# A change to a kernel

A Trainium2 kernel in raw Bass. Each change is traced through the code before it is run; then its result is given, and at the end why.

## The inputs

From the reference program:

~~~python
D_MODEL = 1024
BATCH = 1
SEQ = 1024
DEPTH = 1
DEC_BATCH = 8
DEC_SEQ = 4
PAST_LEN = 4096
PAGE_SIZE = 128
N_Q_HEADS = 8
N_KV_HEADS = 2
Q_PER_KV = N_Q_HEADS // N_KV_HEADS
HEAD_DIM = 64
ATTN_WIDTH = N_Q_HEADS * HEAD_DIM
KV_WIDTH = N_KV_HEADS * HEAD_DIM
CMP_BLOCK = 32
CMP_STRIDE = 16
CMP_RATIO = CMP_BLOCK // CMP_STRIDE
SLC_BLOCK = 64
N_SELECT = 16
WINDOW = 512
WIN_Q_BLOCK = 128
SLC_Q_BLOCK = 64
SSM_WIDTH = D_MODEL // 2
SSM_GROUP = 16
N_SSM_GROUPS = SSM_WIDTH // SSM_GROUP
SSM_STATE = 64
DT_MIN = 1e-3
DT_MAX = 1e-1
N_BUCKETS = 32
MAX_DISTANCE = 128
D_FF = 4 * D_MODEL
IN_SPLITS = (ATTN_WIDTH,) + (KV_WIDTH,) * 6 + (3 * N_Q_HEADS, SSM_WIDTH, D_MODEL, D_MODEL)
IN_WIDTH = sum(IN_SPLITS)
RMS_EPS = 1e-6
NEG_INF = -1e30
TINY = 1e-30
kernel_name = 'nsa_s5_parallel_hybrid_step'
~~~

The reference program's inputs, by name, type and shape:

~~~text
x_prompt: float32 [1, 1024, 1024]
x_sample: float32 [8, 4, 1024]
cache_k_cmp: float32 [1, 320, 128, 2, 64]
cache_v_cmp: float32 [1, 320, 128, 2, 64]
cache_k_slc: float32 [1, 320, 128, 2, 64]
cache_v_slc: float32 [1, 320, 128, 2, 64]
cache_k_win: float32 [1, 8, 512, 2, 64]
cache_v_win: float32 [1, 8, 512, 2, 64]
state_ssm_re: float32 [1, 8, 32, 64]
state_ssm_im: float32 [1, 8, 32, 64]
page_table: int32 [8, 32]
c_prompt: float32 [1, 1024]
c_sample: float32 [8, 1024]
rel_bias: float32 [32, 8]
w_ada: float32 [1, 1024, 6144]
b_ada: float32 [1, 6144]
g_norm_mix: float32 [1, 1024]
g_norm_mlp: float32 [1, 1024]
w_in: float32 [1, 1024, 3864]
cmp_pe: float32 [1, 2, 32, 64]
cmp_w1: float32 [1, 2, 32, 64, 64]
cmp_b1: float32 [1, 2, 64]
cmp_w2: float32 [1, 2, 64, 64]
ssm_lambda_re: float32 [1, 32, 64]
ssm_lambda_im: float32 [1, 32, 64]
ssm_log_dt: float32 [1, 32]
ssm_b_re: float32 [1, 32, 64, 16]
ssm_b_im: float32 [1, 32, 64, 16]
ssm_c_re: float32 [1, 32, 16, 64]
ssm_c_im: float32 [1, 32, 16, 64]
ssm_d: float32 [1, 512]
w_glu: float32 [1, 512, 512]
w_br_attn: float32 [1, 512, 1024]
w_br_ssm: float32 [1, 512, 1024]
w_out: float32 [1, 1024, 1024]
w_ff1: float32 [1, 1024, 4096]
w_ff2: float32 [1, 4096, 1024]
g_final: float32 [1024]
~~~

## The kernel

This version passes the check below. Parts that the changes do not touch are left out, as marked.

~~~python
from contextlib import ExitStack
import numpy as np
import concourse.bass as bass
from concourse import mybir
ALU = mybir.AluOpType
ACT = mybir.ActivationFunctionType
F32 = mybir.dt.float32
F32R = mybir.dt.float32r
I32 = mybir.dt.int32
U32 = mybir.dt.uint32
AXX = mybir.AxisListType.X
P = 128
D = 1024
KD = D // P
T = 1024
TB = T // P
NSEQ, TS = 8, 4
NS = NSEQ * TS
NT = T + NS
SL = NT // 3
HQ, G, R, HD = 8, 2, 4, 64
KVW = G * HD
PAST, PAGE = 4096, 128
NPAGE = PAST // PAGE
NPHYS = 5 * NSEQ * NPAGE // 4
CHK = 16
WIN = 512
# ... lines 28 to 46 left out
def load_wait(eng, sem, n):
    eng.wait_ge(sem, 16 * n)
# ... lines 49 to 53 left out
    def sem(name):
        taken.append(nc.alloc_semaphore(name=f"{name}_{stage}"))
        return taken[-1]
# ... lines 57 to 67 left out
def stage_inputs(nc, e):
    NBLK = ADA_EARLY // 4
    with ExitStack() as c:
        sb = lambda n, s, d=F32: c.enter_context(nc.sbuf_tensor(n, s, d))
        sem = stage_semaphores(nc, c, "in")
# ... lines 73 to 114 left out
        def _(act):
# ... lines 116 to 143 left out
            for k in range(KD // 2):
                act.activation(e.hT[:, k, 0:T], e.hT[:, k, 0:T], ACT.Identity, bias=e.mod[:, k, 0:1], scale=amp[:, k, 0:1]).then_inc(modulated, 1)
# ... lines 146 to 203 left out
        def _(dve):
# ... lines 205 to 239 left out
            for k in range(KD // 2, KD):
                dve.tensor_scalar(e.hT[:, k, 0:T], e.hT[:, k, 0:T], amp[:, k, 0:1], e.mod[:, k, 0:1], ALU.mult, ALU.add).then_inc(modulated, 1)
# ... lines 242 to 249 left out
def stage_ssm(nc, e):
# ... lines 251 to 253 left out
    with ExitStack() as c:
        sb = lambda n, s, d=F32: c.enter_context(nc.sbuf_tensor(n, s, d))
        sem = stage_semaphores(nc, c, "ssm")
# ... lines 257 to 264 left out
        big = sb("big", [P, 4 * NT])
# ... lines 266 to 391 left out
        def _(pe):
# ... lines 393 to 409 left out
            for i in range(LC + 1):
                if i >= 2:
                    pe.wait_ge(S["u_kept"], i - 1)
                for k in range(KD):
                    if i < LC:
                        mm = pe.matmul(bank[6 + i % 2], e.hT[:, k, 0:T].rearrange("p (c k) -> p c k", k=LC)[:, :, i], wu[:, k, :],
                                       start=(k == 0), stop=(k == KD - 1))
                        continue
                    for t in range(TS):
                        mm = pe.matmul(bank[6 + i % 2][32 * t:32 * t + NSEQ, :], e.hT[:, k, T:NT].rearrange("p (n t) -> p n t", t=TS)[:, :, t],
# ... lines 420 to 444 left out
            def inputs(half):
                for ci in range(2):
                    for jj in range(H8):
                        j = half * H8 + jj
# ... lines 449 to 556 left out
        def _(act):
# ... lines 558 to 615 left out
            for b in range(LC):
                act.wait_ge(S["z_turned"], b + 1)
                act.activation(zT[:, :, 0:T].rearrange("p q (c k) -> p q c k", k=LC)[:, :, :, b],
                               bank[6 + b % 2][:, :].rearrange("p (q c) -> p q c", q=4), ACT.Copy).then_inc(S["z_kept"], 1)
            act.wait_ge(S["z_turned"], LC + 1)
            for k in range(TS):
                ins = act.activation(zT[:, :, T:NT].rearrange("p q (n t) -> p q n t", t=TS)[:, :, :, k],
# ... lines 623 to 629 left out
        def _(dve):
# ... lines 631 to 733 left out
            for half in range(2):
                j0 = half * H8
                jj = slice(j0, j0 + H8)
                dve.wait_ge(S["g_turned"], 4 * half + 4)
# ... lines 738 to 741 left out
                dve.wait_ge(S["inputs_done"], half + 1)
# ... lines 743 to 755 left out
                if half:
# ... lines 757 to 769 left out
                dve.wait_ge(S["states_scanned"], half + 1)
# ... lines 771 to 789 left out
def table_steps(nc, e, sb, sem):
# ... lines 791 to 798 left out
    bias_table_loaded, masked_row_set, onehot_loaded, bias_products, line_kept, lines_stored, bias_tiles_loaded, cleared, near_bias_kept, cmp_weights_loaded, cmp_rows_loaded, pe_turned, cmp_bias_kept, cmp_bias_products, pages_loaded, row_index_step, queries_laid = (sem(n) for n in (
        "bias_table_loaded", "masked_row_set", "onehot_loaded", "bias_products", "line_kept", "lines_stored", "bias_tiles_loaded", "cleared", "near_bias_kept", "cmp_weights_loaded", "cmp_rows_loaded", "pe_turned", "cmp_bias_kept", "cmp_bias_products",
        "pages_loaded", "row_index_step", "queries_laid"))
    rb = nc.dram_tensor("bias_lines", (P, HQ, BW), F32, kind="Internal").ap()
    bank = e.bank
    line_ap = lambda off, ap: bass.AP(tensor=rb.tensor, offset=off, ap=ap)
    def loads(sp):
        sp.dma_start(tab[0:NB, :], e.rel_bias).then_inc(bias_table_loaded, 16)
        sp.dma_start(oh[:, :], e.onehot_in).then_inc(onehot_loaded, 16)
        for kv in range(2):
            sp.dma_start(perow[:, kv, :], e.cmp_pe[0, kv].rearrange("(a s) d -> a (s d)", s=2)).then_inc(cmp_rows_loaded, 16)
            sp.dma_start(b1row[:, kv, :], e.cmp_b1[:, kv, :]).then_inc(cmp_rows_loaded, 16)
        for kv in range(2):
            for j in range(2):
                sp.dma_start(e.w1T[:, kv, :, j, :], e.cmp_w1[0, kv, 16 * j:16 * j + 16].rearrange("(a s) d e -> (s d) a e", s=2))\
                  .then_inc(cmp_weights_loaded, 16)
            sp.dma_start(e.w2[:, kv, :], e.cmp_w2[0, kv]).then_inc(cmp_weights_loaded, 16)
        for sub in range(8):
            sp.dma_start(ptab[sub:P:8, :], bass.AP(tensor=e.page_table.tensor, offset=0, ap=[[1, 16], [16, 2 * NSEQ]]),
                         allow_slow_non_contiguous=True).then_inc(pages_loaded, 16)
    def store_line(sp, q):
        sp.wait_ge(line_kept, 1)
        sp.dma_start(rb[32 * q:32 * q + 32].rearrange("p h w -> h p w"), line[:, None, :].to_broadcast([HQ, 32, BW])).then_inc(lines_stored, 16)
    def spread(sp, m):
# ... lines 823 to 835 left out
    def loaded(sp):
        load_wait(sp, bias_tiles_loaded, 2 + 4 * 7)
        load_wait(sp, cmp_weights_loaded, 6)
    def clear(pool):
        pool.memset(e.bnew[:, :, :], NEG).then_inc(cleared, 1)
        pool.memset(e.qbd[:, :, :], 0.0).then_inc(cleared, 1)
    def queries(pool):
        pool.wait_ge(cleared, 2)
        for g in range(G):
            for r in range(R):
                a = (g * R + r) * TS
                ins = pool.tensor_copy(e.qbd[g * HD:(g + 1) * HD, :, a:a + TS],
                                       e.qT[g * HD:(g + 1) * HD, r, T:NT].rearrange("p (n t) -> p n t", t=TS))
                ins.then_inc(queries_laid, 1)
                pool.wait_ge(queries_laid, g * R + r + 1)
    def lines(pe):
# ... lines 852 to 860 left out
        for kv in range(2):
            mm = pe.transpose(bank[7][:, 256 + kv * 16:256 + kv * 16 + 16], perow[:, kv, :], e.ident[0:16, 0:16])
        mm.then_inc(pe_turned, 1)
    def compressor_bias(pe):
# ... lines 865 to 868 left out
        for kv in range(2):
            o = bank[6][0:HD, kv:kv + 1]
            for x in range(16):
                pe.matmul(o, e.w1T[:, kv, x % 8, x // 8, :], peT[:, kv, x:x + 1], start=(x == 0), stop=False)
            mm = pe.matmul(o, b1row[:, kv, :], e.ones[0:1, 0:1], start=False, stop=True)
        mm.then_inc(cmp_bias_products, 1)
    def near_bias(act):
# ... lines 876 to 878 left out
    def mask_row(dve):
        dve.memset(tab[NB:NB + 1, :], NEG).then_inc(masked_row_set, 1)
    def keep_line(dve):
# ... lines 882 to 885 left out
    def keep_compressor_bias(dve):
        dve.wait_ge(cmp_bias_products, 1)
        for kv in range(2):
            dve.tensor_copy(e.cbias[:, kv:kv + 1], bank[6][0:HD, kv:kv + 1]).then_inc(cmp_bias_kept, 1)
    def rows(dve):
        load_wait(dve, pages_loaded, 8)
        dve.tensor_copy(pf[:, :], ptab[:, :]).then_inc(row_index_step, 1)
        dve.wait_ge(row_index_step, 1)
# ... lines 894 to 914 stand in the diff
        h_hi, h_split, w_hi, w_split, products, kept, turned, rows_kept, values_laid, ones_set = (sem(n) for n in (
            "h_hi", "h_split", "w_hi", "w_split", "products", "kept", "turned", "rows_kept", "values_laid", "ones_set"))
        w_loaded = [sem(f"w_loaded{i}") for i in range(2)]
        rows_stored = [sem(f"rows_stored{i}") for i in range(2)]
        block = c.enter_context(nc.Block())
        win = e.w_in[0].rearrange("(k p) n -> p k n", p=P)
# ... lines 921 to 926 left out
        def loads_of(x):
            return sum(2 if NK <= y < NK + R else 1 for y in range(x % 2, x + 1, 2))
        @block.sync
        def _(sp):
            prompt_out = (e.p_k_cmp, e.p_v_cmp, e.p_k_slc, e.p_v_slc, e.p_k_win, e.p_v_win)
            sample_out = (e.s_k_cmp, e.s_v_cmp, e.s_k_slc, e.s_v_slc, e.s_k_win, e.s_v_win)
            for x in range(NX):
                if x >= 2:
                    sp.wait_ge(products, 3 * (x - 1))
                if NK <= x < NK + R:
                    for g in range(G):
                        a = Q0 + (g * R + x - NK) * HD
                        sp.dma_start(arena[:, x % 2, :, g * HD:(g + 1) * HD], win[:, :, a:a + HD]).then_inc(w_loaded[x % 2], 16)
                else:
                    a = KV0 + ROWS_OF[x] * KVW if x < NK else GN0
# ... lines 942 to 946 left out
                if 4 <= x < 4 + NK:
# ... lines 948 to 950 left out
                    first = 0 if i < 4 else TB - WIN // P
                    sp.dma_start(prompt_out[i][0, 0].rearrange("(b p) g d -> p b (g d)", p=P), rows[:, j % 2, first:TB, :]).then_inc(rows_stored[j % 2], 16)
                    if i < 4:
                        sp.dma_start(sample_out[i][0].rearrange("n t g d -> (n t) (g d)"), rows[0:NS, j % 2, TB, :]).then_inc(rows_stored[j % 2], 16)
                    else:
                        sp.dma_start(sample_out[i][0, :, WIN - TS:WIN].rearrange("n t g d -> n t (g d)"),
                                     rows[0:NS, j % 2, TB, :]).then_inc(rows_stored[j % 2], 16)
                if x >= 7:
                    t_spread(sp, x - 7)
            for i in range(2):
                load_wait(sp, rows_stored[i], NK)
            t_loaded(sp)
        @block.gpsimd
        def _(pool):
            t_clear(pool)
            pool.memset(e.vslc[:, :, HD:2 * HD], 1.0).then_inc(ones_set, 1)
            pool.memset(e.vwin[:, :, HD:2 * HD], 1.0).then_inc(ones_set, 1)
            for b, (j, dst) in enumerate(((1, e.vslc), (3, e.vwin))):
                pool.wait_ge(rows_kept, 3 * (j + 1))
                for g in range(G):
                    pool.tensor_copy(dst[:, :, 2 * g * HD:(2 * g + 1) * HD], rows[:, j % 2, 0:TB, g * HD:(g + 1) * HD]).then_inc(values_laid, 1)
# ... lines 972 to 977 stand in the diff
                if x == 2:
                    t_lines(pe)
                if x == 8:
                    t_compressor_bias(pe)
                pe.wait_ge(w_split, x + 1)
                for s in range(3):
# ... lines 984 to 990 left out
                if 1 <= x <= NK:
                    j = x - 1
                    pe.wait_ge(kept, 3 * (j + 1))
                    held = turn_in[:, j // 2, :] if j % 2 and j < 4 else turn_in[:, j % 2, :] if j >= 4 else e.kT[:, j // 2, :]
                    for b, (t0, t1) in enumerate(batches):
# ... lines 996 to 1001 left out
                        mm.then_inc(turned, 1)
        @block.scalar
        def _(act):
# ... lines 1005 to 1012 left out
            for x in range(NX):
                for s in range(3):
# ... lines 1015 to 1017 left out
                    if x >= NK + R:
                        ins = act.activation(e.gates[:, third(s)], src[0:3 * HQ, 0:SL], ACT.Sigmoid)
                    elif x >= NK:
                        ins = act.activation(e.qT[:, x - NK, third(s)], src[:, 0:SL], ACT.Copy, scale=HD ** -0.5)
                    elif x in (0, 2):
                        ins = act.activation(e.kT[:, x // 2, third(s)], src[:, 0:SL], ACT.Copy)
                    else:
                        if x >= 4:
                            act.wait_ge(turned, 3 * (2 * (x - 4) + 2))
                        ins = act.activation(turn_in[:, x // 2 if x < 4 else x % 2, third(s)], src[:, 0:SL], ACT.Copy)
# ... lines 1028 to 1033 left out
        def _(dve):
# ... lines 1035 to 1044 left out
            for x in range(1, NX):
                if x == 2:
                    t_keep_line(dve)
                if x == 3:
                    t_rows(dve)
                if x == 8:
                    t_keep_compressor_bias(dve)
                if x < NX - 1:
                    weights_lo(x + 1)
                if x <= NK:
                    j = x - 1
                    if j >= 2:
                        load_wait(dve, rows_stored[j % 2], 2 * (j // 2))
                        if j in (3, 5):
                            dve.wait_ge(values_laid, 3 * (j // 2))
                    for b, (t0, t1) in enumerate(batches):
                        n = valid(t0)
                        dve.wait_ge(turned, 3 * j + b + 1)
# ... lines 1063 to 1075 stand in the diff
        xlo = sb("x_lo", [P, 8, 512], F32R)
        low = sb("low", [HD, 512])
        hid = sb("hid", [HD, G, 256])
        w1hi = sb("w1_hi", [P, 2, 8, 2, HD], F32R)
        w1lo = nc.alloc_sbuf_tensor_at("w1_lo", [P, 2, 8, 2, HD], F32R, offset=e.at_w1)
        pages_landed = [sem(f"pages_landed{i}") for i in range(2)]
        prompt_rows_landed = [sem(f"prompt_rows_landed{i}") for i in range(2)]
        (w1_hi_set, w1_split, regrouped, turned, hi_kept, lo_kept, pairs_done, low_kept, sums_done, hidden_done, outputs_done, outputs_kept,
         hidden_cleared) = (sem(n) for n in (
            "w1_hi_set", "w1_split", "regrouped", "turned", "hi_kept", "lo_kept", "pairs_done", "low_kept", "sums_done", "hidden_done", "outputs_done",
            "outputs_kept", "hidden_cleared"))
        block = c.enter_context(nc.Block())
        bank = e.bank
        rows = [x.rearrange("a b (c s) g d -> (a b c) (s g d)", s=CHK) for x in (e.cache_k_cmp, e.cache_v_cmp)]
        by_group = lambda t: t.rearrange("p (g c) -> p g c", g=G)
# ... lines 1091 to 1096 stand in the diff
        def regrouping(i, half):
            return (byg[:, i % 2, half, :, :, :].rearrange("p g s d -> p s g d"),
                    raw[:, i % 2, half, :].rearrange("p (s g d) -> p s g d", g=G, d=HD))
# ... lines 1100 to 1128 stand in the diff
                o = bank[6 + i % 2]
                if kv == 0:
                    for g in range(G):
                        mm = pe.matmul(o[g * HD:(g + 1) * HD, 0:C], e.w2[:, 0, :], hid[:, g, 0:C], start=True, stop=True)
                else:
                    for half in range(max(C // P, 1)):
                        m = min(C, P)
                        for g in range(G):
                            a = half * P + g * HD
                            mm = pe.matmul(o[0:m, a:a + HD], hid[:, g, half * P:half * P + m], e.w2[:, 1, :], start=True, stop=True)
                mm.then_inc(outputs_done, 1)
# ... lines 1140 to 1149 stand in the diff
                    for g in range(G):
                        s = 2 * (2 * sp2 + a)
# ... lines 1152 to 1158 stand in the diff
            for i in range(NI):
                C, kv = NCK[i], i % 2
                out = bank[4 + i % 2][:, 0:G * C]
                if i >= 2:
                    pe.wait_ge(sums_done, i - 1)
                for sp in range(8):
                    if sp % 2 == 0:
                        pe.wait_ge(lo_kept, first[i] + (sp // 2 + 1) * NH[i])
                    hi, lo = (w[:, kv, sp, :, :].rearrange("p j e -> p (j e)") for w in (w1hi, w1lo))
                    x = slice(0, G * C)
# ... lines 1169 to 1173 left out
                    if i + 1 < NI and NH[i + 1] == 1 and sp % 2 == 1:
                        turn(i + 1, sp // 2)
                    if i + 1 < NI and NH[i + 1] == 2 and sp % 2 == 1:
# ... lines 1177 to 1180 left out
            second(NI - 1)
        def move(i, b, dst):
            m, half, sp2 = min(NCK[i], P), b % NH[i], b // NH[i]
            src = bank[(first[i] + b) % 4][:, 0:4 * m].rearrange("p (a g c) -> p a g c", a=2, g=G)
            to = dst[:, 2 * sp2:2 * sp2 + 2, 0:G * NCK[i]].rearrange("p a (g c) -> p a g c", g=G)[:, :, :, half * P:half * P + m]
            return src, to
        @block.scalar
        def _(act):
            def keep_hi(i, b):
                act.wait_ge(turned, first[i] + b + 1)
                if i >= 1 and b % NH[i] == 0:
                    act.wait_ge(pairs_done, 4 * (i - 1) + b // NH[i] + 1)
                src, to = move(i, b, xhi)
                act.activation(to, src, ACT.Copy).then_inc(hi_kept, 1)
            def keep_low(i):
                C = NCK[i]
                act.wait_ge(pairs_done, 4 * (i + 1))
                if i >= 1:
                    act.wait_ge(sums_done, i)
                act.activation(low[:, 0:G * C], bank[4 + i % 2][HD:P, 0:G * C], ACT.Copy).then_inc(low_kept, 1)
            def hidden(i):
                C = NCK[i]
# ... lines 1203 to 1209 stand in the diff
                    keep_low(i - 2)
                n = 4 * NH[i] if i < NI else 0
                for b in range(n):
                    keep_hi(i, b)
                    if b == n // 2 - 1:
                        if i >= 2:
                            hidden(i - 2)
                if i == NI:
                    hidden(NI - 2)
            keep_low(NI - 1)
            hidden(NI - 1)
        @block.vector
        def _(dve):
            def keep_lo(i, b):
                dve.wait_ge(hi_kept, first[i] + b + 1)
                src, to = move(i, b, xlo)
                dve.tensor_tensor(to, src, move(i, b, xhi)[1], ALU.subtract).then_inc(lo_kept, 1)
            def sums(i):
                C = NCK[i]
                dve.wait_ge(low_kept, i + 1)
                if i >= 1:
                    dve.wait_ge(outputs_done, i)
# ... lines 1232 to 1243 stand in the diff
                    ins = dve.tensor_copy(e.kcT[:, n, :], o[:, 0:C])
                else:
                    ins = dve.tensor_copy(e.vc[:, n, :, :], o[:, 0:2 * P].rearrange("p (h f) -> p h f", h=2))
                ins.then_inc(outputs_kept, 1)
# ... lines 1248 to 1254 stand in the diff
                if i >= 3:
                    keep(i - 3)
                for b in range(n):
                    if b == 0 and i >= 2:
                        sums(i - 2)
                    keep_lo(i, b)
                if i == NI:
                    sums(NI - 2)
            keep(NI - 2)
            sums(NI - 1)
            keep(NI - 1)
# ... lines 1266 to 1277 left out
def stage_prompt(nc, e):
# ... lines 1279 to 1286 left out
    assert NADA == len(ada_at)
# ... lines 1288 to 1322 left out
    with ExitStack() as c:
        sb = lambda n, s, d=F32: c.enter_context(nc.sbuf_tensor(n, s, d))
        sem = stage_semaphores(nc, c, "prompt")
        gT = sb("gT", [P, TB, 3 * HQ])
        pr = sb("pr", [P, NPR, T])
# ... lines 1328 to 1334 left out
        klo = sb("k_lo", [P, 2, G, T], F32R)
        kst = sb("k_stack", [P, 2, G, T], F32R)
        q_hi, q_lo, q_crossed, k_hi, k_ready, k_cleared, k_crossed = (sem(n) for n in ("q_hi", "q_lo", "q_crossed", "k_hi", "k_ready", "k_cleared", "k_crossed"))
        (gates_turned, gates_kept, scores_done, dve_chain, maxima_done, exps_done, reciprocals_done, scaled, cmp_scaled, turned, turned_kept,
         values_done, outputs_kept) = (sem(n) for n in (
            "gates_turned", "gates_kept", "scores_done", "dve_chain", "maxima_done", "exps_done", "reciprocals_done", "scaled", "cmp_scaled", "turned",
# ... lines 1341 to 1356 left out
        def _(sp):
# ... lines 1358 to 1367 left out
            for j in range(NADA):
                if j % R == 2 and j // R + 1 < TB:
                    cross(j // R + 1)
                if j >= 2:
                    sp.wait_ge(turned, number["ada", j - 2] + 1)
                a = (ADA_EARLY + j) * P
                sp.dma_start(wada[:, j % 2], e.w_ada[0].rearrange("(k p) n -> p k n", p=P)[:, :, a:a + P]).then_inc(ada_loaded[j % 2], 16)
                if j == 2 * R:
                    sp.dma_start(gscr, e.gates[:, T:NT]).then_inc(gates_stored, 16)
                if 3 * R <= j < 3 * R + NSEQ:
                    load_wait(sp, gates_stored, 1)
                    n = j - 3 * R
                    for br in range(3):
                        sp.dma_start(e.gd[32 * (n % 4):32 * (n % 4) + 32, n // 4, br:br + 1],
                                     bass.AP(tensor=gscr.tensor, offset=br * HQ * NS + n * TS, ap=[[NS, HQ], [1, TS]]),
# ... lines 1383 to 1385 left out
        def _(pe):
# ... lines 1387 to 1422 left out
            def turn(u):
# ... lines 1424 to 1428 left out
                for y in range(-(-tiles[u] // 4)):
# ... lines 1430 to 1432 left out
                    mm.then_inc(turned, 1)
# ... lines 1434 to 1456 left out
            for s in range(NU + LAG + 4):
# ... lines 1458 to 1464 left out
                if v in ada_at:
                    x = ada_at[v]
                    load_wait(pe, ada_loaded[x % 2], x // 2 + 1)
                    ada_products(pe, free_bank(number["ada", x])[:, 0:P], wada[:, x % 2], e.scT).then_inc(turned, 1)
                if v - 2 in ada_at:
# ... lines 1470 to 1472 left out
                    ada_sums(pe, b[:, 0:NC9], partial[:, :], e).then_inc(turned, 1)
# ... lines 1474 to 1514 left out
        def _(act):
            def copies(u):
                n = U[u][5] // HQ if is_cmp(u) else P
                for y in range(-(-tiles[u] // 4)):
                    t0, t1 = 4 * y, min(4 * y + 4, tiles[u])
                    x = number["turn", u, y]
                    act.wait_ge(turned, x + 1)
# ... lines 1522 to 1532 left out
            act.activation(kst[0:HD, :, 0, :], e.kT[0:HD, :, 0:T], ACT.Copy).then_inc(k_hi, 1)
            for s in range(NU + LAG + 5):
# ... lines 1535 to 1537 left out
                if v in ada_at:
                    g = number["ada", ada_at[v]]
                    act.wait_ge(turned, g + 1)
                    act.activation(partial[:, :], turn_bank(g)[:, 0:P], ACT.Copy).then_inc(turned_kept, 1)
                if v - 2 in ada_at:
                    f = ADA_EARLY + ada_at[v - 2]
                    g = number["mod", ada_at[v - 2]]
                    act.wait_ge(turned, g + 1)
# ... lines 1546 to 1551 left out
                if s < NU:
                    act.wait_ge(maxima_done, s + 1)
                    if s >= NPR:
                        act.wait_ge(turned, turned_after[s - NPR])
# ... lines 1556 to 1562 left out
        def _(dve):
# ... lines 1564 to 1572 left out
            dve.tensor_copy(kst[HD:P, :, 1, :], e.kT[HD:P, :, 0:T]).then_inc(k_hi, 1)
            dve.wait_ge(k_hi, 2)
            for br in range(2):
                for g in range(G):
                    h = slice(g * HD, (g + 1) * HD)
                    dve.tensor_tensor(klo[h, br, g, :], e.kT[h, br, 0:T], kst[h, br, g, :], ALU.subtract).then_inc(k_ready, 1)
            def maxima(u):
                qb, r, br, g, lo, n = U[u]
                dve.wait_ge(scores_done, u + 1)
                if br == CMP:
                    w = n // HQ
                    c0 = max(0, 8 * qb - 9)
                    rows = cmp_score(u).rearrange("p g (r n) -> p g r n", r=R)
                    near = rows[:, :, :, c0:w]
                    link(dve.tensor_tensor(near, near, e.bc[:, :, c0 - (8 * qb - 9):16].rearrange("p (g r) c -> p g r c", g=G), ALU.add))
                    link(dve.tensor_reduce(cmax[:, :, :], rows, AXX, ALU.max))
                    dve.tensor_tensor(rows, rows, cmax[:, :, :].unsqueeze(3).to_broadcast([P, G, R, w]), ALU.subtract).then_inc(maxima_done, 1)
# ... lines 1590 to 1625 left out
def stage_decode(nc, e):
    NR = 8
    NBAT, M = 2, 4
    W = PAST + NS
    BLK = 64
    NBK = PAST // BLK
# ... lines 1632 to 1635 left out
    with ExitStack() as c:
        sb = lambda n, s, d=F32: c.enter_context(nc.sbuf_tensor(n, s, d))
        sem = stage_semaphores(nc, c, "decode")
        ring_own = sb("ring", [P, NR - 1, CHK, KVW])
        spare = e.bt[:, :, :].rearrange("p h x -> p (h x)").rearrange("p (s x) -> p s x", s=CHK)
# ... lines 1641 to 1675 left out
        rows = [x.rearrange("a b (c s) g d -> (a b c) (s g d)", s=CHK) for x in (e.cache_k_slc, e.cache_v_slc)]
# ... lines 1677 to 1694 left out
        def _(pool):
            for x in range(NBAT * 16):
                kv, b, half, m = x // 16, x // 8 % 2, x // 4 % 2, x % 4
                if 8 <= x < 24:
                    pool.wait_ge(keys_turned, KG * ((x - 8) // 8) + M * (4 * half + 4) + m + 1)
                elif x >= 24:
                    pool.wait_ge(values_read, 4 * half + m + 1)
                col = 2 * (M * b + m) + half
                pool.indirect_dma_start(ring[x % NR].rearrange("p s x -> p (s x)"), None, rows[kv],
                                        bass.IndirectOffsetOnAxis(ap=e.rowidx[:, col:col + 1], axis=0)).then_inc(ring_landed[x % NR], 16)
        @block.tensor
        def _(pe):
            def keys(b, y):
                for m in range(M):
# ... lines 1709 to 1711 left out
                    elif (y - 1) % 4 == 0:
# ... lines 1713 to 1732 left out
            def turn(b, y):
# ... lines 1734 to 1738 left out
                for t in range(4 * y, min(4 * y + 4, NTL)):
# ... lines 1740 to 1742 left out
                    elif t < TSLC:
# ... lines 1744 to 1752 left out
            for b in range(NBAT):
# ... lines 1754 to 1759 left out
                for i in range(2):
                    mm = pe.matmul(bank[4][:, 256 + 32 * i:288 + 32 * i], q4, e.kT[:, i, T:NT], start=True, stop=True)
# ... lines 1762 to 1770 left out
            for b in range(NBAT):
# ... lines 1772 to 1778 left out
                def add(m, v, t, k=P, first=False):
                    return pe.matmul(bank[6][32 * m:32 * m + 32, 0:P], wt(t)[0:k, 32 * m:32 * m + 32], v, start=first, stop=False,
                                     skip_group_check=True)
                for half in range(2):
                    for m in range(M):
                        add(m, e.vc[:, M * b + m, half, :], TCMP + half, first=half == 0)
# ... lines 1785 to 1793 left out
                for half in range(2):
                    for s in range(CHK):
                        for m in range(M):
                            x = 16 + 8 * b + 4 * half + m
                            if s == 0:
                                load_wait(pe, ring_landed[x % NR], x // NR + 1)
                            mm = add(m, ring[x % NR][:, s, :], TSLC + CHK * half + s)
                            if s == CHK - 1:
# ... lines 1802 to 1844 left out
        def _(dve):
# ... lines 1846 to 1861 left out
            def first_scores(b):
# ... lines 1863 to 1866 left out
                link(tt(Ss[b][:, PAST:W], bank[4][:, 256:288], e.bnew[:, b, :], ALU.add))
# ... lines 1868 to 1908 left out
            def tail_bias(b):
                dve.wait_ge(scores_kept, GRP * (b + 1))
                last = Ss[b][:, PAST // 2:PAST].rearrange("p (s c) -> p s c", c=P)[:, :, P - 8:P]
                link(tt(last, last, e.btail[:, :].rearrange("p (c s) -> p s c", s=CHK), ALU.add))
            def selected(b, half):
                v = Ss[b][:, half * PAST // 2:(half + 1) * PAST // 2].rearrange("p (s j c) -> p s j c", s=CHK, c=4)
                k = scs[b][:, half * 32:half * 32 + 32].unsqueeze(1).unsqueeze(3).to_broadcast([P, CHK, 32, 4])
# ... lines 1916 to 1920 left out
            def outputs(b):
# ... lines 1922 to 1924 left out
                for g in range(G):
                    h = slice(g * HD, (g + 1) * HD)
                    dst = e.oT[h, :, T + 16 * b:T + 16 * b + 16].rearrange("p r (m t) -> p r m t", t=TS)
# ... lines 1928 to 1986 left out
TOK = (0, 346, 702, NT)
PAIR = ("attn", "ssm")
def stage_tail(nc, e):
# ... lines 1990 to 1998 left out
    M = T - TOK[2]
    rows = lambda tb: P if tb < TB else NS
    groups = ((0, 1), (2, 3, 4), (5, 6, 7, 8))
    with ExitStack() as c:
        sem = stage_semaphores(nc, c, "tail")
        names = iter(range(99))
        place = lambda o, shape, d=F32: nc.alloc_sbuf_tensor_at(f"tail{next(names)}", shape, d, offset=o)
        RAW, WIDE = KD * NT * 4, KD * (NT + NSH) * 4
# ... lines 2007 to 2013 left out
        assert at_ring >= nc.sbuf_base and nc.sbuf_top >= at_lo
# ... lines 2015 to 2018 left out
        rstd = place(at_temps, [P, NT])
        sqn = place(at_temps + NT * 4, [P, 2, 356])
        cb = place(at_temps + NT * 4 + 2848, [P, 2, NSH])
        tmp = place(at_temps + NT * 4 + 2944, [P, NS])
        amp = place(at_temps + NT * 4 + 3072, [P, KD, NC9])
        ohi, olo, shi, slo = (place(at_parts + i * RAW // 2, [P, 4, NT], F32R) for i in range(4))
        ahi, alo = (place(at_parts + i * RAW, [P, KD, NT], F32R) for i in range(2))
        hhi, hlo = place(at_hi, [P, KD, NT], F32R), place(at_lo, [P, KD, NT], F32R)
        xT = place(at_hi, [P, KD, NT])
        mixT = place(at_mix, [P, KD, NT])
        nhi, nlo = (place(o, [P, KD, NT + NSH], F32R) for o in (at_lo, at_mix))
# ... lines 2030 to 2064 left out
        def _(sp):
            for x in range(NLOAD):
# ... lines 2067 to 2085 left out
                elif x < MLP0:
# ... lines 2087 to 2097 left out
            for g in groups:
                for tb in g:
# ... lines 2100 to 2102 left out
                    sp.dma_start(out, yrow[0:rows(tb), tb, :]).then_inc(e.y_stored[tb % 3], 16)
# ... lines 2104 to 2106 left out
        def _(pe):
# ... lines 2108 to 2114 left out
            def down(x, s):
# ... lines 2116 to 2122 left out
                elif u:
                    pe.wait_ge(root, u)
                gemm(bank[4 + u % 4][:, 0:width(s)], x, ahi, alo, tok(s), every).then_inc(downs, 1)
            def turn(i):
                tb, part = turns[i]
                n = rows(tb)
# ... lines 2129 to 2185 left out
            for s in range(3):
                for x in (LAST, LAST + 1):
# ... lines 2188 to 2195 left out
                    elif x == LAST:
# ... lines 2197 to 2203 left out
        def _(act):
# ... lines 2205 to 2209 left out
            def parts_hi(s):
                for raw, hi, _ in sources:
                    act.activation(hi[:, :, tok(s)], raw[:, :, tok(s)], ACT.Copy).then_inc(o_hi, 1)
# ... lines 2213 to 2228 left out
            def norm_in(v):
# ... lines 2230 to 2238 left out
                a, m = TOK[s], min(width(s), T - TOK[s])
                ins = act.activation(nhi[:, f, NSH + a:NSH + a + m], xT[:, f, a:a + m], ACT.Copy, scale=amp[:, f, 0:1])
                if s == 2:
                    act.wait_ge(scaled_samples, f + 1)
                    ins = act.activation(nhi[:, f, NSH + T:NSH + NT], tmp[:, :], ACT.Copy)
# ... lines 2244 to 2250 left out
            def relu(u):
# ... lines 2252 to 2254 left out
                m = min(width(s), T - TOK[s])
# ... lines 2256 to 2266 left out
            def square_rows(i):
                tb, part = turns[i]
                n, w = rows(tb), (ROWS[part][1] - ROWS[part][0]) * P
# ... lines 2270 to 2275 left out
            def finish(g):
# ... lines 2277 to 2281 left out
                for tb in groups[g]:
                    if tb % 2:
                        n = rows(tb)
# ... lines 2285 to 2351 left out
        def _(dve):
            def parts_lo(s):
                for i, (raw, hi, lo) in enumerate(sources):
                    dve.wait_ge(o_hi, 2 * s + i + 1)
                    dve.tensor_tensor(lo[:, :, tok(s)], raw[:, :, tok(s)], hi[:, :, tok(s)], ALU.subtract).then_inc(o_split, 1)
# ... lines 2357 to 2369 left out
            def add(done, u, b, f, s, gate_at, added):
                a, m = TOK[s], min(width(s), T - TOK[s])
# ... lines 2372 to 2377 left out
                if s == 2:
# ... lines 2379 to 2381 left out
                    ins = dve.tensor_tensor(xT[:, f, T:NT], xT[:, f, T:NT], tmp[:, :], ALU.add)
                ins.then_inc(added, 1)
            def norm_lo(v):
                f, s = v // 3, v % 3
                a, m = TOK[s], min(width(s), T - TOK[s])
# ... lines 2387 to 2392 left out
                if s == 2:
                    ins = dve.tensor_tensor(nlo[:, f, NSH + T:NSH + NT], tmp[:, :], nhi[:, f, NSH + T:NSH + NT], ALU.subtract)
                ins.then_inc(n_split, 1)
            def chained_samples(f):
                dve.tensor_tensor(by_token(tmp[:, :]), by_token(xT[:, f, T:NT]), wide(amp[:, f, 1:NC9]), ALU.mult).then_inc(scaled_samples, 1)
# ... lines 2398 to 2423 left out
            def keep_rows(i):
                tb, part = turns[i]
                n, (k0, k1) = rows(tb), ROWS[part]
# ... lines 2427 to 2429 left out
            def finish(g):
# ... lines 2431 to 2440 left out
                for tb in groups[g]:
                    if tb % 2 == 0:
                        n = rows(tb)
# ... lines 2444 to 2510 left out
            for s in range(3):
                for f in (6, 7):
# ... lines 2513 to 2517 left out
                    elif f == 6:
# ... lines 2519 to 2524 left out
def stages(nc, e):
    kept = ExitStack()
    e.ossmT = kept.enter_context(nc.sbuf_tensor("ossmT", [P, SSM // P, NT], F32, side="right"))
    with nc.sbuf_tensor("hT", [P, KD, NT], F32, side="right") as hT:
        e.hT = hT
        with nc.sbuf_tensor("wu", [P, KD, SSM], F32, side="right") as wu:
            e.wu = wu
            with nc.sbuf_tensor("xT", [P, KD, NT], F32, side="right") as xT:
# ... lines 2533 to 2537 left out
        sb = lambda n, s, d=F32: attn.enter_context(nc.sbuf_tensor(n, s, d))
        e.qT = sb("qT", [P, R, NT])
        e.kT = sb("kT", [P, 2, NT])
        e.vslc = sb("vslc", [P, TB, 3 * HD])
        e.vwin = sb("vwin", [P, TB, 3 * HD])
        e.vnew = sb("vnew", [NS, 2, KVW])
        e.gates = sb("gates", [3 * HQ, NT])
# ... lines 2545 to 2551 left out
        e.rowidx = sb("rowidx", [P, NSEQ * 2], U32)
        e.kcp = sb("kcp", [P, T // CHK])
        e.vcp = sb("vcp", [T // CHK, 3 * HD])
        e.kcT = sb("kcT", [P, NSEQ, 256])
        e.vc = sb("vc", [P, NSEQ, 2, KVW])
        weights = ExitStack()
        sb2 = lambda n, s, d=F32: weights.enter_context(nc.sbuf_tensor(n, s, d))
# ... lines 2559 to 2565 stand in the diff
            with weights:
                stage_compress(nc, e)
            e.oT = outer.enter_context(nc.sbuf_tensor("oT", [P, R, NT], F32, side="right"))
            stage_prompt(nc, e)
            stage_decode(nc, e)
        stage_tail(nc, e)
    kept.close()
def build(nc, ins, outs):
    e = Env()
    (e.x_prompt, e.x_sample, e.cache_k_cmp, e.cache_v_cmp, e.cache_k_slc, e.cache_v_slc, e.cache_k_win, e.cache_v_win,
# ... lines 2576 to 2583 left out
    e.g_final_row = g_final
    with ExitStack() as c:
        sb = lambda n, s, d=F32: c.enter_context(nc.sbuf_tensor(n, s, d))
        e.ps = c.enter_context(nc.psum_tensor("ps", [P, 8 * 512], F32))
        e.bank = [e.ps[:, 512 * i:512 * (i + 1)] for i in range(8)]
        sem = lambda n: c.enter_context(nc.semaphore(n))
# ... lines 2590 to 2595 stand in the diff
        e.ones = e.consts[:, C_ONES:C_ONES + P]
        e.condsum = e.consts[:, C_CSUM:C_CSUM + NC9]
        e.eps = e.consts[:, C_EPS:C_EPS + 1]
        e.winmask = e.consts[:, C_WINM:C_WINM + P]
        e.sumr = e.consts[:, C_SUMR:C_SUMR + P]
        e.winhead = e.consts[:, C_WINH:C_WINH + TS]
# ... lines 2602 to 2605 left out
        e.h_keep = nc.dram_tensor("h_keep", (P, KD, NT), F32, kind="Internal").ap()
        e.x_keep = nc.dram_tensor("x_keep", (P, KD, NT), F32, kind="Internal").ap()
        stages(nc, e)
def plan_consts():
# ... lines 2610 to 2621 left out
    put("cmprow", (k[:, None] >= CHK * 2 - 1).astype(np.float32))
# ... lines 2623 to 2634 left out
def one_hot():
# ... lines 2636 to 2644 left out
    return np.concatenate([out, out[:, ::-1]], axis=1)
_INS = ['x_prompt', 'x_sample', 'cache_k_cmp', 'cache_v_cmp', 'cache_k_slc', 'cache_v_slc', 'cache_k_win', 'cache_v_win',
# ... lines 2647 to 2650 left out
_OUTS = [(1, T, D), (NSEQ, TS, D)] + [(1, 1, T, G, HD)] * 4 + [(1, 1, WIN, G, HD)] * 2 + [(1, 1, SG, SP)] * 2 \
    + [(1, NSEQ, TS, G, HD)] * 4 + [(1, NSEQ, WIN, G, HD)] * 2 + [(1, NSEQ, SG, SP)] * 2
def kernel(**inputs):
# ... lines 2654 to 2659 left out
    arrays["in_consts"] = np.concatenate([a for _, a in _PARTS.values()], axis=1)
# ... lines 2661 to 2667 left out
~~~

## The check

Each version is built for the chip and then run in the instruction-level simulator with its race detector on. The run must end, and the outputs must be finite and agree with the reference within bounds. A version can fail by a data race, a semaphore race, a deadlock, NaN or inf, wrong values, a read of memory that it has not written, or a refusal by the build. The simulator fills memory that was never written with NaN and refuses most reads of bytes that still belong to an earlier tile.

## Change 1, to the kernel above

~~~diff
--- before.py
+++ after.py
@@ -894,21 +894,26 @@
         dve.tensor_scalar(pf[:, :], pf[:, :], 8.0, e.consts[:, C_SUB:C_SUB + 1], ALU.mult, ALU.add).then_inc(row_index_step, 1)
         dve.wait_ge(row_index_step, 2)
         dve.tensor_copy(e.rowidx[:, :], pf[:, :]).then_inc(row_index_step, 1)
-    return loads, store_line, spread, loaded, clear, queries, lines, compressor_bias, near_bias, mask_row, keep_line, keep_compressor_bias, rows
+    def rows_ready(pool):
+        pool.wait_ge(row_index_step, 3)
+    return loads, store_line, spread, loaded, clear, queries, lines, compressor_bias, near_bias, mask_row, keep_line, keep_compressor_bias, rows, rows_ready
 ROWS_OF = (2, 3, 4, 5, 0, 1)
 def stage_project(nc, e):
     NK, NX = len(ROWS_OF), len(ROWS_OF) + R + 1
     with ExitStack() as c:
         sb = lambda n, s, d=F32: c.enter_context(nc.sbuf_tensor(n, s, d))
         sem = stage_semaphores(nc, c, "proj")
+        e.at_pages = nc.sbuf_base
+        turn_in = sb("turn_in", [P, 2, NT])
+        rows = sb("rows", [P, 2, TB + 1, KVW])
+        assert nc.sbuf_base >= e.at_pages + 2 * CHK * KVW * 4
+        first_pages = nc.alloc_sbuf_tensor_at("first_pages", [P, 2, CHK * KVW], F32, offset=e.at_pages)
         hhi = sb("h_hi", [P, KD, NT], F32R)
         at_raw = nc.sbuf_base
         arena = sb("w_raw", [P, 2, KD, P])
         whi = sb("w_hi", [P, 2, KD, P], F32R)
-        turn_in = sb("turn_in", [P, 2, NT])
-        rows = sb("rows", [P, 2, TB + 1, KVW])
         (t_loads, t_store_line, t_spread, t_loaded, t_clear, t_queries, t_lines, t_compressor_bias, t_near_bias, t_mask_row, t_keep_line,
-         t_keep_compressor_bias, t_rows) = table_steps(nc, e, sb, sem)
+         t_keep_compressor_bias, t_rows, t_rows_ready) = table_steps(nc, e, sb, sem)
         at_h = nc.sbuf_usable_end // 32 * 32 - (SSM // P) * NT * 4 - KD * NT * 4
         wlo = nc.alloc_sbuf_tensor_at("w_lo", [P, 2, KD, P], F32R, offset=at_raw)
         hlo = nc.alloc_sbuf_tensor_at("h_lo", [P, KD, NT], F32R, offset=at_h)
@@ -972,6 +977,15 @@
                 pool.tensor_copy(e.vnew[:, b, :], rows[0:NS, j % 2, TB, :]).then_inc(values_laid, 1)
             pool.wait_ge(kept, 3 * (NK + R))
             t_queries(pool)
+            for i in range(2):
+                load_wait(pool, rows_stored[i], NK)
+            pool.wait_ge(turned, 3 * NK)
+            pool.wait_ge(values_laid, 6)
+            t_rows_ready(pool)
+            key_rows = e.cache_k_cmp.rearrange("a b (c s) g d -> (a b c) (s g d)", s=CHK)
+            for half in range(2):
+                pool.indirect_dma_start(first_pages[:, half, :], None, key_rows,
+                                        bass.IndirectOffsetOnAxis(ap=e.rowidx[:, half:half + 1], axis=0)).then_inc(e.first_pages_landed, 16)
         @block.tensor
         def _(pe):
             for x in range(NX):
@@ -1063,13 +1077,15 @@
                         dve.tensor_copy(rows[0:n, j % 2, t0:t1, :],
                                         bank[4 + (3 * j + b) % 2][0:n, 0:(t1 - t0) * P].rearrange("p (t n) -> p t n", n=P)).then_inc(rows_kept, 1)
 def stage_compress(nc, e):
-    NI = 2 + 2 * NSEQ
-    NCK = [T // CHK] * 2 + [PAST // CHK] * (2 * NSEQ)
-    NH = [1] * 2 + [2] * (2 * NSEQ)
+    NPG = 2 * NSEQ
+    NI = NPG + 2
+    NCK = [PAST // CHK] * NPG + [T // CHK] * 2
+    NH = [2] * NPG + [1] * 2
     first = [sum(4 * h for h in NH[:i]) for i in range(NI + 1)]
     with ExitStack() as c:
         sb = lambda n, s, d=F32: c.enter_context(nc.sbuf_tensor(n, s, d))
         sem = stage_semaphores(nc, c, "cmp")
+        assert nc.sbuf_base == e.at_pages
         raw = sb("raw", [P, 2, 2, CHK * KVW])
         byg = sb("byg", [P, 2, 2, G, CHK, HD])
         xhi = sb("x_hi", [P, 8, 512], F32R)
@@ -1091,6 +1107,7 @@
         @block.sync
         def _(sp):
             for i, src in enumerate((e.p_k_cmp, e.p_v_cmp)):
+                sp.wait_ge(turned, first[NPG + i - 1])
                 for g in range(G):
                     sp.dma_start(byg[0:T // CHK, i, 0, g, :, :], src[0, 0].rearrange("(c s) g d -> c s g d", s=CHK)[:, :, g, :])\
                       .then_inc(prompt_rows_landed[i], 16)
@@ -1100,29 +1117,30 @@
         @block.gpsimd
         def _(pool):
             def gather(i):
-                n, kv = (i - 2) // 2, i % 2
-                if i >= 4:
-                    pool.wait_ge(regrouped, 2 * (i - 3))
+                n, kv = i // 2, i % 2
+                if i >= 2:
+                    pool.wait_ge(regrouped, 2 * (i - 1))
                 for half in range(2):
                     col = 2 * n + half
                     pool.indirect_dma_start(raw[:, i % 2, half, :], None, rows[kv],
                                             bass.IndirectOffsetOnAxis(ap=e.rowidx[:, col:col + 1], axis=0)).then_inc(pages_landed[i % 2], 16)
-            for i in range(2):
-                load_wait(pool, prompt_rows_landed[i], 2)
-            gather(2)
-            gather(3)
-            for i in range(2, NI):
-                load_wait(pool, pages_landed[i % 2], 2 * (i // 2))
-                pool.wait_ge(turned, first[i - 1])
+            gather(1)
+            for i in range(NPG):
+                if i == 0:
+                    load_wait(pool, e.first_pages_landed, 2)
+                else:
+                    load_wait(pool, pages_landed[i % 2], 2 * (i // 2 + i % 2))
+                if i >= 2:
+                    pool.wait_ge(turned, first[i - 1])
                 for half in range(2):
                     dst, src = regrouping(i, half)
                     pool.tensor_copy(dst, src).then_inc(regrouped, 1)
-                if i + 2 < NI:
+                if i + 2 < NPG:
                     gather(i + 2)
         @block.tensor
         def _(pe):
             def second(i):
-                n, kv, C = (i - 2) // 2, i % 2, NCK[i]
+                kv, C = i % 2, NCK[i]
                 pe.wait_ge(hidden_done, i + 1)
                 if i >= 2:
                     pe.wait_ge(outputs_kept, i - 1)
@@ -1140,10 +1158,10 @@
             def turn(i, b):
                 m = min(NCK[i], P)
                 y, half, sp2 = first[i] + b, b % NH[i], b // NH[i]
-                if b == 0 and i < 2:
-                    load_wait(pe, prompt_rows_landed[i], 2)
+                if b == 0 and i >= NPG:
+                    load_wait(pe, prompt_rows_landed[i % 2], 2)
                 elif b == 0:
-                    pe.wait_ge(regrouped, 2 * (i - 1))
+                    pe.wait_ge(regrouped, 2 * (i + 1))
                 if y >= 4:
                     pe.wait_ge(lo_kept, y - 3)
                 for a in range(2):
@@ -1152,7 +1170,7 @@
                         o = (a * G + g) * m
                         mm = pe.transpose(bank[y % 4][:, o:o + m], byg[0:m, i % 2, half, g, s:s + 2, :].rearrange("p s d -> p (s d)"), e.ident[0:m, 0:m])
                 mm.then_inc(turned, 1)
-            for b in range(4):
+            for b in range(4 * NH[0]):
                 turn(0, b)
             pe.wait_ge(hidden_cleared, 1)
             pe.wait_ge(w1_split, 1)
@@ -1203,7 +1221,7 @@
                 act.wait_ge(sums_done, i + 1)
                 act.activation(hid[:, :, 0:C - 1], hid[:, :, 0:C - 1], ACT.Silu, bias=e.cbias[:, i % 2:i % 2 + 1]).then_inc(hidden_done, 1)
             act.activation(w1hi[:, :, :, :, :], e.w1T[:, :, :, :, :], ACT.Copy).then_inc(w1_hi_set, 1)
-            for b in range(4):
+            for b in range(4 * NH[0]):
                 keep_hi(0, b)
             for i in range(1, NI + 1):
                 if i >= 2:
@@ -1232,12 +1250,12 @@
                 dve.tensor_tensor(hid[:, :, 0:C - 1], by_group(bank[4 + i % 2][0:HD, 0:G * C])[:, :, 0:C - 1],
                                   by_group(low[:, 0:G * C])[:, :, 1:C], ALU.add).then_inc(sums_done, 1)
             def keep(i):
-                n, kv, C = (i - 2) // 2, i % 2, NCK[i]
+                n, kv, C = i // 2, i % 2, NCK[i]
                 dve.wait_ge(outputs_done, i + 1)
                 o = bank[6 + i % 2]
-                if i == 0:
+                if i == NPG:
                     ins = dve.tensor_copy(e.kcp[:, :], o[:, 0:C])
-                elif i == 1:
+                elif i == NPG + 1:
                     for g in range(G):
                         ins = dve.tensor_copy(e.vcp[:, 2 * g * HD:(2 * g + 1) * HD], o[0:C, g * HD:(g + 1) * HD])
                 elif kv == 0:
@@ -1248,7 +1266,7 @@
             dve.memset(hid[:, :, :], 0.0).then_inc(hidden_cleared, 1)
             dve.wait_ge(w1_hi_set, 1)
             dve.tensor_tensor(w1lo[:, :, :, :, :], e.w1T[:, :, :, :, :], w1hi[:, :, :, :, :], ALU.subtract).then_inc(w1_split, 1)
-            for b in range(4):
+            for b in range(4 * NH[0]):
                 keep_lo(0, b)
             for i in range(1, NI + 1):
                 n = 4 * NH[i] if i < NI else 0
@@ -2559,7 +2577,7 @@
         e.at_w1 = nc.sbuf_base
         e.w1T = sb2("w1T", [P, 2, 8, 2, HD])
         e.w2 = sb2("w2c", [HD, 2, HD])
-        e.cbias = sb2("cbias", [HD, 2])
+        e.cbias = sb2("cbias", [HD, 8])
         stage_project(nc, e)
     with outer:
         with attn:
@@ -2590,6 +2608,7 @@
         e.states_stored, e.caches_stored = sem("states_stored"), sem("caches_stored")
         e.wu_loaded = sem("wu_loaded")
         e.x_stored = sem("x_stored")
+        e.first_pages_landed = sem("first_pages_landed")
         e.y_stored = [sem(f"y_stored{i}") for i in range(3)]
         e.consts = sb("consts", [P, NCONST])
         e.ident = e.consts[:, C_IDENT:C_IDENT + P]
~~~

### Trace

1. The hunks, in order.
 - `table_steps`: new `rows_ready`, which waits `row_index_step` 3.
 - `stage_project`: `turn_in` and `rows` are allocated first; `first_pages` is laid over them at `e.at_pages`; pool gets waits and two indirect loads on `e.first_pages_landed`.
 - `stage_compress` constants: pages are items 0..15, prompt rows 16..17; new base assertion.
 - SP waits `turned` before the prompt loads.
 - Pool: new indices, counts and `gather(1)`.
 - PE: `turn` waits, 8 first turns, unused `n` dropped.
 - ACT and DVE: 8 first keeps; `keep` renumbered.
 - `cbias` becomes [HD, 8]; one semaphore is added.

2. Placement. `turn_in` is 2·1056·4 = 8448 bytes and `rows` is 2·9·128·4 = 9216, so 17664 against the asserted 16384. `first_pages[:, half, :]` starts at half·8192, exactly where `raw[:, 0, half, :]` starts when `raw` begins at `e.at_pages`. Between `stage_project(nc, e)` and `with weights:` only two `with` lines stand, so the base is the same in both stages. `cbias` now takes 32 bytes, w2 512 and w1T 8192, all multiples of 32. The project total grows by at most 24 bytes; `at_raw` still follows `hhi` and `wlo` still covers `w_raw`.

3. Can the early gather overwrite live `turn_in` or `rows`? Each j issues two stores and each parity has three j, so `rows_stored[i]` reaches 6 DMAs; `load_wait(pool, rows_stored[i], NK)` needs all six. These follow the DVE writes. Pool's reads give two copies plus one `vnew` copy for two values: `values_laid` 6. PE's turns of all six j give 3·6 = 18 = `3 * NK`, its reads of `turn_in` among them, and they follow ACT's writes. All readers and writers are covered.

4. The index: `rowidx` is the third `row_index_step` increment, and `t_rows_ready` waits 3. DVE reaches `t_rows` at x == 3 without needing pool's tail. The load is issued by GpSimd, the engine the Trainium skill's DMA page assigns to indirect transfers. Two loads share one semaphore, but its only wait is for 32, the sum of both. That page says only the full count means that data landed, and the full sum is what is asked. The semaphore belongs to the outer context, so it is not one of the stage's own.

5. Pool in compress. `gather(1)` fills `raw[:, 1]`, not touched by `first_pages`. Trip i=0 waits 32, copies twice (`regrouped` 2), then `gather(2)` waits 2. Trip 1 waits `pages_landed[1]` at 2·(0+1) = 2 DMAs; then `gather(3)` waits 4. Trip 2 waits parity 0 at 2·(1+0) = 2: gather 2 is the first on that semaphore. Trip 3 waits 4; trip 14 waits 14, trip 15 waits 16. Only one gather pair per parity is outstanding, so no other increments can meet these waits. For `byg`, trip 2 waits `turned` 8, item 0 whole; trips 0 and 1 meet fresh slots.

6. Prompt loads into `byg`. i=0 waits `first[15]` = 120, meaning items 0..14 are turned, and item 14 was the last user of slot 0. i=1 waits `first[16]` = 128, item 15 for slot 1. Pool's copies precede these turns through `regrouped`. PE waits both DMAs before `turn(16, 0)` and `turn(17, 0)`. The removed pool wait on prompt rows guarded pool's later overwrite, which no longer exists.

7. Does the start deadlock? `turn(0, 4)` waits `lo_kept` 1; ACT does `keep_hi(0, 0)` after `w1_hi_set`, DVE follows with `keep_lo(0, 0)`. The eight turns ask up to `lo_kept` 4. DVE's `hidden_cleared` and `w1_split` come before its keeps, so PE's next waits are met. In i=0, turn 1 uses y=8..15 and asks `lo_kept` 5..12; values above 8 need keeps of item 1, whose `xhi` waits ask `pairs_done` from 1, made in the same item earlier.

8. The transition 15 → 16, where NH falls from 2 to 1. During i=15, turns y=128..131 come at sp 1, 3, 5, 7 and ask `lo_kept` 125..128, all tiles of item 15. ACT's `keep_hi(16, 1)` asks `pairs_done` 62 and `turned` 130, both reached at sp=3. `hidden(14)` follows b = n//2-1 = 1. In a steady trip it follows b=3, also reached at sp=3. PE's call sites of `second` inside the loop are left out; the hidden result becomes ready at the same sp as in steady state, so their position still suits.

9. The end. For i=18, ACT does `keep_low(16)`, `hidden(16)`, then item 17; DVE does `keep(15)`, `sums(16)`, `keep(16)`, `sums(17)`, `keep(17)`. `keep` writes `kcp` at 16, `vcp` at 17, and `kcT`/`vc` with n = i//2 in 0..7, matching `gather`'s columns 2n and 2n+1.

10. What did running prompt first supply? `hid` is cleared once, and items write only `0:C - 1`. For pages that is 0:255, so column 255 stays zero. For prompt it is 0:63, yet `second` reads 0:64. Column 63 was zero; now it holds the last page's hidden value. Hence `kcp` column 63 and `vcp` row 63 become finite junk. Is either used?

11. In `maxima`, `near` is `c0:w` and is added to `e.bc[:, :, c0 - (8 * qb - 9):16]`. Equal widths force w = 8·qb + 7: 7 for qb=0, and 63 for qb=7. Scores therefore cover columns 0..62 at most. `copies` takes `U[u][5] // HQ` = 63 rows for the compressed tiles, so row 63 of `vcp` has no matching weight row. The stale column is written but outside what the prompt uses; the exact value matmul is left out.

12. PSUM and PE legality. Prompt turns use m=64, so 256 columns of one bank; `turn` still waits `lo_kept` y-3 before reusing bank y % 4. `sums` waits `outputs_done` i before `hid` changes. Same-bank accesses stay ordered under the renumbering.

13. Weighing. The riskiest new access is the gather over `turn_in` and `rows`, closed by `pool.wait_ge(turned, 3 * NK)` with the stores and `values_laid` waits. The subtle one is stale `hid` column 63, closed by the width 8·qb + 7. No step gives a failure; the forecast is that the version passes, with some doubt left on unprinted readers of `kcp` and `vcp`.

Verdict before the run: it passes the check (chance of passing: 82 in 100).

### Result

The version read memory that it had not written, or went out of bounds.

~~~text
RuntimeError: Attempt to read data for sbuf tensor raw (id: 94) accessed memory that's potentially conflicting with
  - first_pages_1992 (line 910, 
~~~

## Trying a fix

The message, cut after `line 910,`, refuses a read through `raw` of bytes that conflict with `first_pages`. Line 910 of the failing version is the `alloc_sbuf_tensor_at("first_pages", ...)` that the change added. The two indirect loads in `stage_project` write 2·8192 bytes at `e.at_pages` under that tensor. In `stage_compress`, `raw` starts at the same base, and trip 0 waits for 32 on `e.first_pages_landed`, then `regrouping(0, half)` reads `raw[:, 0, half, :]`. No `gather(0)` has written those bytes under `raw`, so equal addresses do not suffice: they still belong to `first_pages`. Item 0 must be read through the tensor that wrote it. `regrouping` is the one printed source of those reads; the page items from 1 are gathered into `raw` and need nothing.

~~~diff
--- before.py
+++ after.py
@@ -908,5 +908,5 @@
         rows = sb("rows", [P, 2, TB + 1, KVW])
         assert nc.sbuf_base >= e.at_pages + 2 * CHK * KVW * 4
-        first_pages = nc.alloc_sbuf_tensor_at("first_pages", [P, 2, CHK * KVW], F32, offset=e.at_pages)
+        first_pages = e.first_pages = nc.alloc_sbuf_tensor_at("first_pages", [P, 2, CHK * KVW], F32, offset=e.at_pages)
         hhi = sb("h_hi", [P, KD, NT], F32R)
         at_raw = nc.sbuf_base
@@ -1113,6 +1113,7 @@
                       .then_inc(prompt_rows_landed[i], 16)
         def regrouping(i, half):
+            src = e.first_pages[:, half, :] if i == 0 else raw[:, i % 2, half, :]
             return (byg[:, i % 2, half, :, :, :].rearrange("p g s d -> p s g d"),
-                    raw[:, i % 2, half, :].rearrange("p (s g d) -> p s g d", g=G, d=HD))
+                    src.rearrange("p (s g d) -> p s g d", g=G, d=HD))
         @block.gpsimd
         def _(pool):
~~~

Item 0 now reads the bytes under the tensor that its loads wrote. `gather(1)` writes only `raw[:, 1]`, from byte 16384 on, and `gather(2)` takes over `raw[:, 0]` only after `regrouped` reaches 2. No count or space total changes. The risk is a fault hidden behind the early stop: the order at the turn from item 15 to 16, or the stale `hid` column 63 reaching an unprinted reader of `kcp` or `vcp`. Chance of passing: 84 in 100.

The patched version passed the check.

The run confirms that reading item 0 through `e.first_pages` satisfies the check and that neither risk in the forecast failed it; the patched version was not run on a chip. Addresses, data, waits and instruction order stay as they were, so the patch quiets the ownership check rather than mending a wrong value. It keeps the whole change.

## Why change 1 failed

The deciding rule is in the stated check: the simulator refuses most reads of bytes that still belong to an earlier tile. Before the change, each slot of `raw` was filled by a `gather` through `raw` itself before `regrouping` read it, so writer and reader shared one tensor. After it, trip 0 read `raw[:, 0]`, whose bytes had last been written through `first_pages`.

A chip would likely be unharmed (not run): the addresses agree, and the DMA page of the Trainium skill says that the full count means the data landed, which the wait for 32 asks.

The trace in hindsight. Step 2 is right that `first_pages[:, half, :]` starts "exactly where `raw[:, 0, half, :]` starts", but it stopped at the addresses and did not ask to which tensor the bytes belong. Step 5 then passed the decisive read with "Trip i=0 waits 32, copies twice", checking the semaphore but not the owner. The printed code showed two separate allocations, one written and the other read.

Step 13 therefore ranked the wrong risk first: the gather over `turn_in` and `rows` was ordered, while its consumer was the fault. The other counts hold on recount: `turned` 18, `values_laid` 6, page waits 2, 4, 14 and 16, and prompt waits 120 and 128. The stale `hid` column 63 of steps 10 and 11 was raised as a risk, not a fault. The patched version leaves it in place and passed.

To carry over. When a load is moved into an earlier stage and lands in an overlay of a later buffer, check that each read uses the handle through which its bytes were last written; equal addresses and a correct semaphore wait do not satisfy this simulator's ownership check.
